# A change to a kernel

A Trainium2 kernel in raw Bass. Each change is traced through the code before it is run; then its result is given, and at the end why.

## The inputs

From the reference program:

~~~python
D_MODEL = 2048
BATCH = 1
SEQ = 256
DEPTH = 1
CHUNK = 64
H_A = 8
DK_A = 128
DV_A = 128
D_A = H_A * DK_A
H_B = 8
DH_B = 128
D_B = H_B * DH_B
N_PAST_CHUNKS = 8
BAND = N_PAST_CHUNKS + 1
REL_FUTURE = CHUNK - 1
REL_PAST = 2 * CHUNK - 1
N_REL = REL_FUTURE + REL_PAST + 1
D_FF = -(-8 * D_MODEL // (3 * 256)) * 256
N_IN = 4 * D_A + 3 * D_B + 2 * D_MODEL
EPS = 1e-6
N_MIXERS = 3
EXPAND = 2
D_INNER = EXPAND * D_MODEL
CHUNK_2 = 128
A_GROUPS = 8
A_GROUP_DIM = D_INNER // A_GROUPS
B_GROUPS = 8
B_GROUP_DIM = D_INNER // B_GROUPS
POOL_WINDOWS = (2, 4, 8, 16)
C_GROUPS = len(POOL_WINDOWS)
C_GROUP_DIM = D_INNER // C_GROUPS
_drawn_inputs = setup_inputs
def setup_inputs(seed=0):
    out = dict(first_inputs(seed))
    for name, value in second_inputs(seed + 1).items():
        if name != "x":
            out[name + "_2"] = value
    return out
def setup_inputs(seed=0):
    import zlib
    import numpy as np
    out = dict(_drawn_inputs(seed))
    spreads = {}
    factors = {'b_gate': 8.0,
     'norm_mix': 5.113,
     'norm_ffn': 15.246,
     'hgrn_lb_logits': 2.679,
     'hgrn_out_gain': 7.382,
     'q_gain': 8.0,
     'k_gain': 8.0,
     'rel_bias': 22.373,
     'a_v_gain_2': 59.624,
     'a_norm_2': 8.0,
     'a_b_s_2': 8.0}
    for name, (base, spread) in spreads.items():
        noise = np.random.default_rng([zlib.crc32(name.encode()), seed]).standard_normal(out[name].shape)
        drawn = base * np.exp(spread * noise) if base else spread * noise
        out[name] = __import__('jax').numpy.asarray(drawn.astype(out[name].dtype))
    for name, factor in factors.items():
        out[name] = (out[name] * factor).astype(out[name].dtype)
    return out
~~~

## The kernel

This version passes the check below. Parts that the changes do not touch are left out, as marked.

~~~python
from contextlib import ExitStack
import concourse.bass as bass
from concourse import mybir
ALU = mybir.AluOpType
ACT = mybir.ActivationFunctionType
F32 = mybir.dt.float32
F32R = mybir.dt.float32r
AX_X = mybir.AxisListType.X
P = 128
T = 256
TB = T // P
D = 2048
# ... lines 13 to 27 left out
NB = 512
UK = 2
RING = 4
LEVELS = 8
MASKED = 7
EXT = 384
MIXED = (2, 4, 6)
MIXED_FIRST = (4, 6)
MIXED_OUT = ((4, 8, 12, 16), (10, 14, 18))
# ... lines 37 to 42 stand in the diff
        self.first, self.stride = first, stride
        self.operand = operand
        self.pair = 2 * self.units
        assert self.pair % RING == 0
    def place(self, j):
        return (j // 2, j % 2) if self.form == "D" else (j % self.units, j // self.units)
class Chain:
    def __init__(self, eng, sem):
        self.eng, self.sem, self.base, self.step, self.at = eng, sem, 0, 0, 0
# ... lines 52 to 62 left out
def build(nc, x, w_in, b_gate, norm_mix, norm_ffn, lb_logits, out_gain, q_gain, k_gain, rel_bias,
# ... lines 64 to 66 left out
    with ctx:
# ... lines 68 to 79 left out
        raw = new("raw", [RING, UK, NB])
        w_hi = new("w_hi", [RING, UK, NB], F32R)
        w_lo = new("w_lo", [RING, UK, NB], F32R)
# ... lines 83 to 107 left out
        ax_two = at("ax_two", [UK, T], shared + 56 * KB)
# ... lines 109 to 116 left out
        a_two = at("a_two", [UK, T], shared + 56 * KB)
# ... lines 118 to 122 left out
        ff_hi = at("ff_hi", [PLACES, UK, T], a_at + 8 * KB, F32R)
        ff_lo = at("ff_lo", [PLACES, UK, T], a_at + 24 * KB, F32R)
# ... lines 125 to 127 left out
        y_hi = at("y_hi", [RING, UK, T], shared + 60 * KB, F32R)
        y_lo = at("y_lo", [RING, UK, T], shared + 68 * KB, F32R)
# ... lines 130 to 157 left out
        small = new("small", [64])
# ... lines 159 to 167 left out
        eps_c, gq_c = small[:, 0:1], small[:, 1:2]
        ssx, rx = small[:, 2:4], small[:, 4:6]
        mneg, psum_, rsum = small[:, 6:8], small[:, 8:10], small[:, 10:12]
        rv, rf = small[:, 12:14], small[:, 14:16]
        ssv = small[:, 16:32].rearrange("p (b g) -> p b g", b=TB)
        ssf = small[:, 32:40].rearrange("p (b g) -> p b g", b=TB)
        head_scale = small[:, 32:40]
        tot = small[:, 40:42]
        mpos = small[:, 42:44]
        ssx2 = small[:, 16:20].rearrange("p (b c) -> p b c", b=TB)
        r_tok = small[:, 44:46]
        head_sq = small[:, 16:16 + TB * H]
        r_x = at("r_x", [1, T], total_at)
        gp = ctx.enter_context(nc.psum_tensor("gp", [P, 2, 2, NB], F32))
        mx = ctx.enter_context(nc.psum_tensor("mx", [P, 4, NB], F32))
        turn_a, turn_b = mx[:, 2:4].rearrange("p a n -> p (a n)"), mx[:, 2:4].rearrange("p a (c t) -> p (a c) t", c=2)
        ext = nc.dram_tensor("ext", [H, EXT], F32, kind="Internal").ap()
        hankel = nc.dram_tensor("hankel", [H, P, T], F32, kind="Internal").ap()
        def sem(name):
            return ctx.enter_context(nc.semaphore(name))
# ... lines 188 to 193 stand in the diff
        op_ready = sem("op_ready")
        tile_turned = sem("tile_turned")
        tile_hi = sem("tile_hi")
        y_ready = sem("y_ready")
        scale_ready = sem("scale_ready")
        s_summed = sem("s_summed")
        s_hi_ready = sem("s_hi_ready")
# ... lines 201 to 211 left out
        z_done = sem("z_done")
# ... lines 213 to 296 left out
        S = [
            Segment(w_in, "T", 2, D, (0, NB), 2 * NB, a_op),
            Segment(w_in, "N", 1, D, (2 * DM, 2 * DM + NB), 2 * NB, a_op),
            Segment(w_in, "D", 1, D, (6 * DM, 6 * DM + NB), 2 * NB, a_op),
            Segment(w_in, "N", 1, D, (3 * DM, 3 * DM + NB), 2 * NB, a_op),
            Segment(w_in, "N", 2, D, (4 * DM, 4 * DM + NB), 2 * NB, a_op),
# ... lines 303 to 313 left out
        QF, IV, AV, G_IN, QK, GATES, PROJ_A, PROJ_B, OUT, FFN_IN, FFN_OUT, V_IN, UG_IN, Y_FIRST, Y_LAST = range(len(S))
        unit0, block0 = [0], [0]
        for s in S:
            unit0.append(unit0[-1] + s.steps * s.pair)
            block0.append(block0[-1] + s.steps * 2)
        OPS = {QF: DT, PROJ_A: H, PROJ_B: H, OUT: DT, FFN_IN: DT, V_IN: DT}
        ALONE = (QF, OUT, FFN_IN, V_IN)
# ... lines 321 to 325 left out
        TURN_M, TURN_H2, TURN_FF, TURN_H3, TURN_Y = 0, 4, 8, 8 + S[FFN_IN].steps, 12 + S[FFN_IN].steps
# ... lines 327 to 339 left out
        def mixed(k, i):
            if k == AV:
                return MIXED
            if k == FFN_OUT:
# ... lines 344 to 350 left out
        for k in (AV, FFN_IN, FFN_OUT, V_IN, UG_IN, Y_FIRST):
# ... lines 352 to 361 left out
        def tiles_ahead(k, i, j):
            ends_soon = isinstance(i, int) and i == S[k].steps - 1 and j >= S[k].pair - RING
            n = (j + RING) % S[k].pair
            if k == Y_LAST and not ends_soon:
                return Y_LAST, n % S[k].units * UK, j % RING
            if k == Y_FIRST and ends_soon:
                return Y_LAST, n * UK, j % RING
            if (k == Y_FIRST or k == UG_IN and ends_soon) and n % 2 == 0:
                return Y_FIRST, n // 2 * UK, n // 2 % PLACES
            if (k == FFN_OUT and not ends_soon or k == FFN_IN and ends_soon) and n % 2 == 0:
                return FFN_OUT, n // 2 * UK, place_of(i if k == FFN_OUT and j + RING == n else (i + 1) * (k == FFN_OUT), n // 2)
            return None
        def place_of(i, u):
# ... lines 375 to 380 stand in the diff
        block = ctx.enter_context(nc.Block())
        @block.sync
        def _(sp):
            def load_x(q):
                cols = slice(q * NB, (q + 1) * NB)
                for b in range(TB):
                    sp.dma_start(x_tok[:, b, cols], x[b * P:(b + 1) * P, cols]).then_inc(x_in[q], 16)
            load_x(0)
            def load(k, i):
                s = S[k]
                for j in range(s.pair):
                    if (k, i) == (0, 0) and j in (2, 4):
                        load_x(j // 2)
                        if j == 4:
# ... lines 395 to 400 stand in the diff
                    src = src.rearrange("(k p) n -> p k n", p=P)
                    if (k, i, j) == (0, 0, 0):
                        sp.dma_start(raw[:, 0, 0], src[:, 0]).then_inc(first_in, 16)
                        sp.dma_start(raw[:, 0, 1], src[:, 1]).then_inc(raw_in[0], 16)
                        continue
                    sp.dma_start(raw[:, j % RING], src).then_inc(raw_in[j % RING], 16)
            load(0, 0)
            with sp.Fori(1, S[0].steps) as i:
                load(0, i)
# ... lines 410 to 415 stand in the diff
            for n, (b, rows, count, cols) in enumerate(((0, rows_v, 1, slice(0, D // 2)), (0, rows_v, 2, slice(D // 2, D)),
                                                        (1, rows_v, 3, LAST_V), (1, rows_a, 1, LAST_A), (1, rows_v, 4, LAST_N))):
                sp.wait_ge(rows, count)
                sp.dma_start(out[b * P:(b + 1) * P, cols], x_tok[:, b, cols]).then_inc(out_done, 16)
            sp.wait_ge(out_done, 16 * 5)
        @block.gpsimd
        def _(pool):
            own = Chain(pool, gp_self)
# ... lines 424 to 479 left out
            pool.wait_ge(val_ready, 2)
            with pool.Fori(0, H) as h:
                pool.wait_ge(s_done, h + 1)
                pool.wait_ge(qk_copied, 8)
                pool.tensor_copy(q_head[:], g_a[:, 1, bass.ds(h, 1)].rearrange("p a t -> p (a t)")).then_inc(head_ready, 1)
                pool.wait_ge(exp_done, h + 1)
                pool.dma_start(hank[:], hankel[bass.ds(h, 1)].rearrange("a p t -> p (a t)")).then_inc(hank_in, 16)
# ... lines 487 to 492 stand in the diff
            with pool.Fori(0, G) as g:
                pool.wait_ge(sv_done, g + 1)
                pool.tensor_copy(v_one[:], v_g[:, bass.ds(g, 1)].rearrange("p a b n -> p (a b) n")).then_inc(v_one_in, 1)
            pool.wait_ge(unit_used, unit0[Y_FIRST])
            pool.dma_start(gain_fin[:, 0], final_norm.partition_broadcast(P)).then_inc(gain_in, 16)
# ... lines 498 to 507 stand in the diff
                        act.wait_ge(tile_hi, TURN_FF + (t + 1) // 4 + 1)
                    else:
                        act.wait_ge(y_ready, (t + 1) // 4 + 1)
                    act.activation(S[k].operand[0][:, place], (ff if k == FFN_OUT else y_all)[:, t:t + UK], ACT.Copy)
# ... lines 512 to 518 stand in the diff
                    if not (last and j >= s.pair - RING):
                        ahead(k, i, j)
                    if j % s.units == s.units - 1 and not (last and j == s.pair - 1):
                        b = j // s.units
                        act.wait_ge(unit_used, after(k, i, j + 1))
                        evac(i, b)
                    if mid is not None:
                        mid(i, j)
            def run(k, evac, per=0, final=False, mid=None, begin=0, end=None):
                steps = (S[k].steps if end is None else end) - final
# ... lines 529 to 541 left out
            act.activation(small[:, 62:63], eps_c, ACT.Copy)
            act.wait_ge(vec_ready, 1)
            def x_hi(g):
                act.wait_ge(turned, g + 1)
                for m in (2 * g, 2 * g + 1):
                    ins = act.activation(a_hi[:, m], mx[:, g % 4, (m % 2) * T:(m % 2 + 1) * T], ACT.Copy, scale=col(GAIN_MIX + m))
# ... lines 548 to 550 left out
            act.activation(w_hi[:, 0, 0], raw[:, 0, 0], ACT.Copy).then_inc(first_hi, 1)
            act.wait_ge(raw_in[0], 16)
            act.activation(w_hi[:, 0, 1], raw[:, 0, 1], ACT.Copy).then_inc(hi_ready, 1)
            x_hi(1)
            split(1, 16, None)
            x_hi(2)
            x_hi(3)
            split(2, 16, None)
            split(3, 16, None)
            act.sem_inc(o_copied, 1)
            act.sem_inc(exp_done, 1)
            def rms(dst, src, dim):
                return act.activation(dst, src, ACT.Sqrt, scale=1.0 / dim, bias=eps_c[0:dst.shape[0]])
            def x_squares(c):
# ... lines 565 to 568 left out
                act.sem_inc(x_squared, 1)
# ... lines 570 to 581 left out
            def x_sums_hi(i, j):
                if j in X_SUMS:
                    n = X_SUMS.index(j)
                    act.wait_ge(sx_summed, n + 1)
                    act.activation(sx_hi[:, n], sx_sum[:], ACT.Copy).then_inc(sx_hi_ready, 1)
            run(QF, none, mid=x_root, end=1)
# ... lines 588 to 606 left out
            def double_ahead(k, i, j):
                u, half = (j + RING) // 2, j % 2
                if u in mixed(k, i) and half == 1:
                    n = mixed(k, i).index(u)
# ... lines 611 to 614 left out
                    act.activation(t_of(k)[1][:], t_of(k)[0][:], ACT.Copy).then_inc(t_hi_ready, 1)
                    if k in (FFN_OUT, Y_FIRST):
                        act.wait_ge(sf_summed, sums_made(k, i, n))
                        act.activation(sf_hi[:], sf_sum[:], ACT.Copy).then_inc(sf_hi_ready, 1)
                else:
                    ahead(k, i, j)
            def parts(k, i):
                act.wait_ge(unit_used, after(k, i, last_unit(k, i) + 1))
                if not (isinstance(i, int) and dbl(k, i) == 0):
                    act.wait_ge(parts_read, dbl(k, i))
                act.activation(c_of(k)[:, 0], mx[:, 0], ACT.Copy)
                act.activation(c_of(k)[:, 1], mx[:, 1], ACT.Copy).then_inc(parts_copied, 1)
# ... lines 627 to 640 left out
            def second_out(i, half):
# ... lines 642 to 644 left out
                act.sem_inc(val_ready, 1)
                if half == 1:
                    act.sem_inc(parts_read, 1)
# ... lines 648 to 651 left out
            def cross_copy(h):
                act.wait_ge(prod_done, h * 3 + 4)
                act.wait_ge(pv_done, h + 1)
                act.activation(p_t[:, P:2 * P], mx[:, 3, 0:P], ACT.Copy).then_inc(cross_copied, 1)
            def out_copy(h):
                act.wait_ge(pv_done, h + 2)
                act.activation(q_a[:, h], mx[:, 3, T:2 * T], ACT.Copy).then_inc(o_copied, 1)
# ... lines 659 to 675 left out
            def qk_copy(n, r):
                act.wait_ge(qk_turned, 2 * n + r + 1)
                h0 = 4 * (n % 2) + 2 * r
                act.activation(g_a[:, 1 + n // 2, h0:h0 + 2].rearrange("p a t -> p (a t)"), mx[:, 2], ACT.Copy,
                               scale=(gq_c, vec[:, 1, K_GAIN:K_GAIN + 1])[n // 2]).then_inc(qk_copied, 1)
# ... lines 681 to 730 left out
            def attention(i, j):
# ... lines 732 to 737 left out
                if u == 2:
                    act.wait_ge(pt_done, h + 1)
                    act.activation(p_t[:], mx[:, 1, 0:3 * P], ACT.Copy).then_inc(pt_copied, 1)
                if u == 3:
                    act.wait_ge(pv_done, h + (H + 2))
                    act.activation(g_a[:, 1, bass.ds(h, 1)].rearrange("p a t -> p (a t)"), mx[:, 3, T:2 * T], ACT.Copy).then_inc(o_copied, 1)
# ... lines 744 to 748 left out
            act.wait_ge(unit_used, unit0[PROJ_A])
            act.wait_ge(o_copied, 2 * H + 1)
            for c in range(2):
                act.activation(a_hi[:, 4 * c:4 * c + 4], q_b[:, 4 * c:4 * c + 4], ACT.Copy).then_inc(op_hi, 4)
# ... lines 753 to 758 left out
            def merged_hi(n):
                act.wait_ge(tile_turned, TURN_M + n + 1)
                act.activation(m_hi[:, 4 * n:4 * n + 4], turn_b, ACT.Copy).then_inc(tile_hi, 1)
# ... lines 762 to 773 left out
            def squares(n):
# ... lines 775 to 778 left out
                if n == 3:
                    act.sem_inc(sq_ready, 1)
            def stat_hi(n, turn, gain):
# ... lines 782 to 784 left out
                if n:
                    act.wait_ge(op_ready, op0[FFN_IN if turn == TURN_H2 else V_IN] + 4 * n)
# ... lines 787 to 789 left out
            def mixed_hi(n, turn):
                act.wait_ge(s_summed, n + (3 if turn == TURN_H3 else 0))
                act.activation(s_hi[:, n - 1], s_sum[:], ACT.Copy).then_inc(s_hi_ready, 1)
            def residual(k, turn, gain):
# ... lines 794 to 796 left out
                def mid(i, j):
                    units = S[k].units
                    n = 2 * i + j // units - 1
                    if k == OUT and (i, j) == (0, 1):
                        merged_hi(3)
                    if j % units == 1 and n >= 0:
                        squares(n)
                    if j % units == 2 and n >= 0:
                        stat_hi(n, turn, gain)
                    if j % units == 5 and n >= 1:
                        mixed_hi(n, turn)
# ... lines 808 to 824 left out
            def ff_copy(i):
                act.wait_ge(tile_turned, i + (TURN_FF + 1))
                act.activation(ff[:, bass.ds(i * 4, 4)].rearrange("p a t -> p (a t)"), turn_a, ACT.Copy).then_inc(tile_hi, 1)
# ... lines 828 to 841 left out
            def rows_hi(n, j):
                if j == 0:
                    scaled_rows(FFN_OUT, n // 2, 0)
                if j == 1:
                    stat_hi(n, TURN_H3, GAIN_A)
                    scaled_rows(FFN_OUT, n // 2, 1)
# ... lines 848 to 856 left out
            def fo_first(i, j):
                if j == 3:
                    ff_copy(S[FFN_IN].steps - 1)
            def fo_second(i, j):
                rows_hi(0, j - 1)
            double_step(FFN_OUT, 0, None, fo_first)
            double_step(FFN_OUT, 1, None, fo_second)
            def v_first(i, j):
# ... lines 865 to 870 left out
                if j == 2:
                    act.wait_ge(ws_turned, 1)
                    act.activation(ws_t[:, 1].rearrange("p g n -> p (g n)"), mx[:, 0:2].rearrange("p a n -> p (a n)"),
                                   ACT.Copy).then_inc(ws_copied, 1)
            def v_out(i, half):
                dst = [v_g[:, bass.ds(i * 2 + half, 1), t].rearrange("p a n -> p (a n)") for t in range(TB)]
                for t, c in enumerate(((0, 3), (2, 1))[half]):
                    own.link(act.activation(dst[t], c_part[:, c], ACT.Gelu_apprx_tanh, scale=r_tok[:, t:t + 1]))
                if half == 1:
                    act.sem_inc(parts_read, 1)
# ... lines 881 to 891 left out
            act.sem_inc(sums, 1)
            def ug(i, half):
                for t, c in enumerate(((0, 3), (2, 1))[half]):
                    ins = act.activation(c_part[:, c], c_part[:, c], (ACT.Gelu_apprx_tanh, ACT.Silu)[half],
                                         scale=r_tok[:, t:t + 1])
                if half == 1:
                    ins.then_inc(ug_acted, 1)
            def sv_copy(g):
# ... lines 900 to 902 left out
                for c in range(4):
                    ins = act.activation(y_one[:, c], mx[:, c // 2, (c % 2) * T:(c % 2 + 1) * T], ACT.Copy,
                                         scale=vec[:, 0, bass.ds(g * 4 + (V_GAIN + c), 1)])
                ins.then_inc(sv_copied, 1)
            def w_copy(g):
                act.wait_ge(tile_turned, g + (TURN_Y + 1))
                act.activation(w_turned.rearrange("p a t -> p (a t)"), turn_a, ACT.Copy).then_inc(tile_hi, 1)
# ... lines 910 to 935 left out
            def block_squares(n):
                fin_square(n, 0)
                own.link(fin_square(n, 1))
                act.sem_inc(fin_squared, 1)
# ... lines 940 to 944 left out
            step(Y_LAST, 0, last_squares, last=True, mid=y_last)
            for t in range(TB):
                own.link(fin_square(3, t))
                act.sem_inc(fin_squared, 1)
                act.wait_ge(sums2, 4 + t)
                rms(rf[:, t:t + 1], tot[:, t:t + 1], D).then_inc(rstd_ready, 1)
            act.wait_ge(scale_ready, 3)
            act.activation(x_tok[:, 1, LAST_A], x_tok[:, 1, LAST_A], ACT.Copy, scale=rf[:, 1:2]).then_inc(rows_a, 1)
# ... lines 953 to 960 stand in the diff
                    hi, lo = S[k].operand
                    dve.tensor_tensor(lo[:, place], src, hi[:, place].bitcast(F32), ALU.subtract)
                dve.tensor_tensor(w_lo[:, slot], raw[:, slot], w_hi[:, slot], ALU.subtract).then_inc(lo_ready, 1)
            def ends(k, i, j):
                return k == OUT and (i, j) == (S[k].steps - 1, S[k].pair - 1)
            def step(k, i, evac, last=False, mid=None):
                s = S[k]
                for j in range(s.pair):
                    if not (last and j >= s.pair - RING):
                        if ends(k, i, j):
                            dve.wait_ge(unit_used, after(k, i, j + 1))
                            evac(i, 1)
                        split(j % RING, after(k, i, RING + j + 1), tiles_ahead(k, i, j))
                    if j % s.units == s.units - 1 and not ends(k, i, j) and not (last and j == s.pair - 1):
                        b = j // s.units
                        dve.wait_ge(unit_used, after(k, i, j + 1))
# ... lines 977 to 979 left out
            def run(k, evac, per=0, final=False, mid=None, begin=0, end=None):
                steps = (S[k].steps if end is None else end) - final
# ... lines 982 to 992 left out
            dve.memset(small[:, 0:1], EPS).then_inc(warm, 1)
            dve.memset(ones[:], 1.0).then_inc(warm, 1)
            dve.memset(gp[:, 0, 0, 0:1], 0.0).then_inc(bank_free[0], 1)
            dve.memset(gp[:, 1, 0, 0:1], 0.0).then_inc(bank_free[1], 1)
            dve.wait_ge(vec_t, 1)
            dve.tensor_copy(vec[:, 0, 0:DT], gp[:, 1, 0, 0:DT]).then_inc(vec_ready, 1)
# ... lines 999 to 1007 left out
            dve.tensor_tensor(w_lo[:, 0, 0], raw[:, 0, 0], w_hi[:, 0, 0], ALU.subtract).then_inc(first_lo, 1)
            dve.wait_ge(hi_ready, 1)
            dve.tensor_tensor(w_lo[:, 0, 1], raw[:, 0, 1], w_hi[:, 0, 1], ALU.subtract).then_inc(lo_ready, 1)
            x_lo(1)
            split(1, 2)
            x_lo(2)
            x_lo(3)
            split(2, 3)
            split(3, 4)
            dve.sem_inc(p_ready, 1)
            def scaled(dst, b, factors):
                dve.tensor_tensor(dst, gp[:, b].rearrange("p a (c t) -> p (a c) t", c=2), factors[:].broadcast_to([P, 4, T]),
                                  ALU.mult).then_inc(bank_free[b], 1)
            def channel_vectors():
# ... lines 1022 to 1026 left out
                dve.tensor_copy(vec[:, 0, DT:ROWS0], gp[:, 1, 0, DT:ROWS0])
                own.link(dve.tensor_copy(vec[:, 1, 0:ROWS1], gp[:, 1, 1, 0:ROWS1]))
                own.link(dve.tensor_scalar(gq_c, vec[:, 1, Q_GAIN:Q_GAIN + 1], DH ** -0.5, None, ALU.mult))
                dve.sem_inc(vec_ready, 1)
# ... lines 1031 to 1034 left out
            def bounds():
                dve.wait_ge(lb_exp, 1)
                own.link(dve.tensor_tensor(lbw[:, 0], lbw[:, 2], lbw[:, 3], ALU.add))
                own.link(dve.reciprocal(lbw[:, 1], lbw[:, 0]))
                own.link(dve.tensor_tensor(lbw[:, 4], lbw[:, 2], lbw[:, 1], ALU.mult))
                own.link(dve.tensor_scalar(lbw[:, 5], lbw[:, 4], -1.0, 1.0, ALU.mult, ALU.add))
            def x_inverse_(i, j):
# ... lines 1042 to 1044 left out
                if j == 5:
                    dve.wait_ge(x_squared, 2)
                    dve.tensor_reduce(ssx, ssx2, AX_X, ALU.add).then_inc(x_summed, 1)
# ... lines 1048 to 1051 left out
                if j == 6:
                    dve.wait_ge(x_rooted, 1)
                    own.link(dve.reciprocal(rx, rx))
                    own.link(dve.tensor_scalar(mpos, ssx, 1.0 / D, EPS, ALU.mult, ALU.add))
                    own.link(dve.tensor_tensor(mneg, rx, rx, ALU.mult))
                    own.link(dve.tensor_tensor(mneg, mneg, mpos, ALU.mult))
                    own.link(dve.tensor_scalar(mneg, mneg, -0.5, 1.5, ALU.mult, ALU.add))
# ... lines 1059 to 1071 left out
            run(QF, qf_first, mid=x_inverse_, end=1)
            def x_sums(i, j):
                if j in X_SUMS:
                    n = X_SUMS.index(j)
                    two = slice(UK * MIXED[n], UK * MIXED[n] + UK)
                    own.link(dve.tensor_tensor(ax_two[:], a_hi[:, two].bitcast(F32), a_lo[:, two].bitcast(F32), ALU.add))
                    a11, a21, a12, a22 = ax_two[:, 0, 0:P], ax_two[:, 0, P:T], ax_two[:, 1, 0:P], ax_two[:, 1, P:T]
                    own.link(dve.tensor_tensor(sx_sum[:, 0], a21, a22, ALU.add))
# ... lines 1080 to 1082 left out
                    dve.sem_inc(sx_summed, 1)
                if j - 1 in X_SUMS:
                    n = X_SUMS.index(j - 1)
                    dve.wait_ge(sx_hi_ready, n + 1)
                    own.link(dve.tensor_tensor(sx_lo[:, n], sx_sum[:], sx_hi[:, n].bitcast(F32), ALU.subtract))
                    dve.sem_inc(sx_ready, 1)
            run(QF, qf_out, mid=x_sums, begin=1)
            def decays(h, buf, part_):
# ... lines 1091 to 1103 left out
                if part_ == 1:
# ... lines 1105 to 1107 left out
                    dve.tensor_scalar(z[:, c3:T], scan[:, c3:T], scan[:, c3 - 1:c3], None, ALU.add)
                    own.link(dve.tensor_scalar(z[:, 0:c1], scan[:, 0:c1], scan[:, c1 - 1:c1], -1.0, ALU.subtract, ALU.mult))
                    dve.tensor_scalar(z[:, 0:c1], z[:, 0:c1], scan[:, c2 - 1:c2], None, ALU.add).then_inc(z_ready, 1)
            def sums_within(h):
                lf = f_a[:, bass.ds(h, 1)].rearrange("p a t -> p (a t)")
                for c in range(T // CHUNK):
                    c0, c1 = c * CHUNK, (c + 1) * CHUNK
                    ins = dve.tensor_tensor_scan(scan[:, c0:c1], ones[:, 0:CHUNK], lf[:, c0:c1], 0.0, ALU.mult, ALU.add)
                own.link(ins)
            def scores(h, b):
# ... lines 1118 to 1123 left out
                own.link(dve.tensor_reduce(dst, masked[:].rearrange("p l t -> p t l"), AX_X, ALU.add))
                dve.tensor_tensor(dst[0:CHUNK, CHUNK:P], dst[0:CHUNK, CHUNK:P],
                                  part8[0:CHUNK, MASKED * P:MASKED * P + CHUNK], ALU.add).then_inc(p_ready, 1)
            def weight_sums(k, i, n, j):
                slots = (j % RING, (j + 1) % RING)
                for q, slot in enumerate(slots):
                    use = (unit0[k] + RING + j + q) // RING + 1
                    dve.wait_ge(raw_in[slot], i * (16 * S[k].pair // RING) + 16 * use)
                if not (isinstance(i, int) and pairs(k, i, n) == 0):
                    dve.wait_ge(t_lo_ready, pairs(k, i, n))
                if k in (FFN_OUT, Y_FIRST):
                    if k == FFN_OUT:
# ... lines 1136 to 1138 left out
                    t = mixed(k, i)[n] * UK
                    f = ff if k == FFN_OUT else y_all
                    a11, a21, a12, a22 = f[:, t, 0:P], f[:, t, P:T], f[:, t + 1, 0:P], f[:, t + 1, P:T]
                    own.link(dve.tensor_tensor(sf_sum[:, 0], a21, a22, ALU.add))
                    dve.tensor_tensor(sf_sum[:, 2], a11, a21, ALU.subtract)
                    own.link(dve.tensor_tensor(sf_sum[:, 1], sf_sum[:, 0], a11, ALU.subtract))
                    dve.tensor_tensor(sf_sum[:, 3], a12, sf_sum[:, 1], ALU.subtract).then_inc(sf_summed, 1)
                (b11, b21), (b12, b22) = [[raw[:, slot, kk] for kk in range(UK)] for slot in slots]
                own.link(dve.tensor_tensor(t_of(k)[0][:, 0], b22, b12, ALU.subtract))
                dve.tensor_tensor(b12, b12, b11, ALU.subtract)
                own.link(dve.tensor_tensor(t_of(k)[0][:, 1], b11, t_of(k)[0][:, 0], ALU.add))
                dve.tensor_tensor(t_of(k)[0][:, 2], b21, t_of(k)[0][:, 1], ALU.subtract).then_inc(t_summed, 1)
            def double_ahead(k, i, j):
# ... lines 1152 to 1158 stand in the diff
                    if k in (FFN_OUT, Y_FIRST):
                        dve.wait_ge(sf_hi_ready, sums_made(k, i, mixed(k, i).index(u)))
                        dve.tensor_tensor(sf_lo[:], sf_sum[:], sf_hi[:].bitcast(F32), ALU.subtract).then_inc(sf_ready, 1)
            def parts(k, i):
                dve.wait_ge(parts_copied, dbl(k, i) + 1)
                dve.wait_ge(t_used, pairs(k, i, len(mixed(k, i))))
                own.link(dve.tensor_tensor(c_of(k)[:, 2], mx[:, 2], c_of(k)[:, 0], ALU.add))
                own.link(dve.tensor_tensor(c_of(k)[:, 3], mx[:, 3], c_of(k)[:, 2], ALU.add))
                own.link(dve.tensor_tensor(c_of(k)[:, 2], c_of(k)[:, 2], c_of(k)[:, 1], ALU.add))
                dve.tensor_tensor(c_of(k)[:, 1], c_of(k)[:, 3], c_of(k)[:, 1], ALU.add).then_inc(parts_added, 1)
            def whole(k, i, half):
                for m in range(TB):
                    if m == 0:
                        dve.wait_ge(z_done, 2 * dbl(k, i) + (half + 1))
                    else:
                        dve.wait_ge(unit_used, after(k, i, S[k].pair - 1 + half))
# ... lines 1175 to 1177 left out
                    ins = dve.tensor_tensor(c_of(k)[:, c], gp[:, half, m], c_of(k)[:, c], ALU.add)
                ins.then_inc(bank_free[half], 1)
            def rows_with_parts(k, i):
                for half in range(2):
                    for m in range(TB):
                        dve.wait_ge(parts_added, dbl(k, i) + 1)
                        xn = x_tok[:, m, (2 * i + half) * NB:(2 * i + half + 1) * NB]
                        ins = dve.tensor_tensor(xn, c_part[:, ((0, 2), (3, 1))[m][half]], xn, ALU.add)
                own.link(ins)
                dve.sem_inc(parts_read, 1)
            def rows_whole(k, i, half):
                for m in range(TB):
                    if m == 0:
                        dve.wait_ge(z_done, 2 * dbl(k, i) + (half + 1))
                    else:
                        dve.wait_ge(unit_used, after(k, i, S[k].pair - 1 + half))
                    xn = x_tok[:, m, (2 * i + half) * NB:(2 * i + half + 1) * NB]
                    ins = dve.tensor_tensor(xn, gp[:, half, m], xn, ALU.add)
                    if k == Y_FIRST:
                        own.link(ins)
                        dve.sem_inc(evac_v, 1)
                if k == Y_FIRST:
                    dve.sem_inc(bank_free[half], 1)
                else:
                    ins.then_inc(bank_free[half], 1)
            def double_step(k, i, head, mid):
                for j in range(S[k].pair):
                    if j == 0 and not (isinstance(i, int) and i == 0):
                        head(i - 1)
                    if j == last_unit(k, i):
                        parts(k, i)
                        if k in (FFN_OUT, Y_FIRST):
                            rows_with_parts(k, i)
                    sooner = k == FFN_IN and isinstance(i, int) and i == S[k].steps - 1
                    if j in (S[k].pair - 3, S[k].pair - 1 - sooner):
                        half = 0 if j == S[k].pair - 3 else 1
                        if k in (FFN_OUT, Y_FIRST):
# ... lines 1215 to 1219 left out
            def double_loop(k, begin, end, head, mid):
                with dve.Fori(begin, end) as i:
                    own.enter(i - begin, 2 * len(MIXED) + 3)
                    double_step(k, i, head, mid)
                    own.leave(end - begin)
            def no_mid(i, j):
                pass
            def hgrn_first(i, j):
                if j == 1:
                    dve.wait_ge(sig_ready, 2)
                    for h in range(H):
                        ins = dve.tensor_scalar(f_a[:, h], f_a[:, h], lbw[:, 5, h:h + 1], lbw[:, 4, h:h + 1], ALU.mult, ALU.add)
                    own.link(ins)
                if j == 2:
                    own.link(dve.tensor_scalar(keys[:], f_a, -1.0, 1.0, ALU.mult, ALU.add))
# ... lines 1235 to 1258 left out
            def qk_sums(i, b):
                dve.wait_ge(qk_squared, 2 * i + b + 1)
                dve.tensor_reduce(head_scale, by_head(qk_tok[:]), AX_X, ALU.add).then_inc(qk_summed, 1)
# ... lines 1262 to 1282 left out
            def norms(i, j):
                if j == 1:
                    dve.wait_ge(sq_ready, 1)
                    dve.tensor_reduce(head_sq, wide[:].rearrange("p a (t d) -> p (a t) d", d=DH), AX_X, ALU.add).then_inc(ms_done, 1)
# ... lines 1287 to 1334 left out
            def proj_a(i, b):
                ga = gate_block(i, b)
                dve.tensor_tensor(ga, gp[:, b], ga, ALU.mult).then_inc(bank_free[b], 1)
            def proj_b(i, b):
                ga, gb = gate_block(i, b), gate_block(i + 2, b)
                own.link(dve.tensor_tensor(gb, gp[:, b], gb, ALU.mult))
                dve.sem_inc(bank_free[b], 1)
                own.link(dve.tensor_tensor(ga, ga, gb, ALU.add))
                dve.sem_inc(evac_v, 1)
# ... lines 1344 to 1373 left out
            def residual(k, turn, gain):
# ... lines 1375 to 1380 left out
                def mid(i, j):
                    units = S[k].units
                    n = 2 * i + j // units - 1
                    if k == OUT and (i, j) == (0, 2):
                        merged_lo(3)
                    if j % units == 3 and n >= 0:
                        stat_lo(n, turn, gain)
                    if j % units == 6 and n >= 1:
                        mixed_lo(n, turn)
                return evac, mid
            def mean_square(r):
                dve.wait_ge(sq_ready, 2 + r)
                own.link(dve.tensor_reduce(tot, ssf, AX_X, ALU.add))
                dve.sem_inc(sums2, 1)
# ... lines 1395 to 1411 left out
            def product(i):
                dve.wait_ge(silu_made, i + 1)
                dve.wait_ge(tile_turned, i + TURN_FF)
                dve.wait_ge(bank_free[1], freed(FFN_IN, i + 1))
# ... lines 1416 to 1450 left out
            def ug_first(i, j):
                if j == 3:
                    dve.wait_ge(sums, 1)
                    own.link(dve.tensor_reduce(tot, ssv, AX_X, ALU.add))
                    dve.sem_inc(sums2, 1)
# ... lines 1456 to 1485 left out
            def fin(i, b):
                for t in range(TB):
                    xf = x_tok[:, t, (2 + b) * NB:(3 + b) * NB]
                    own.link(dve.tensor_tensor(xf, gp[:, b, t], xf, ALU.add))
                    dve.sem_inc(evac_v, 1)
                dve.sem_inc(bank_free[b], 1)
# ... lines 1492 to 1510 left out
            def last_sum(t):
                xf = x_tok[:, t, LAST_N]
                own.link(dve.tensor_tensor(xf, gp[:, 1, t], xf, ALU.add))
                dve.sem_inc(evac_v, 1)
                own.link(dve.tensor_tensor(scaled_last, xf, gain_fin[:, 0, LAST_N], ALU.mult))
                dve.wait_ge(fin_squared, 4 + t)
                own.link(dve.tensor_reduce(tot[:, t:t + 1], ssf[:, t], AX_X, ALU.add))
                dve.sem_inc(sums2, 1)
# ... lines 1519 to 1527 left out
            dve.wait_ge(unit_used, after(Y_LAST, 0, S[Y_LAST].pair))
            last_sum(1)
            dve.sem_inc(scale_ready, 1)
# ... lines 1531 to 1533 left out
        def _(pe):
            def unit(k, i, j, rows=None):
                s = S[k]
                hi, lo = s.operand
                b, u, slot = j // s.units, j % s.units, j % RING
                first_unit = isinstance(i, int) and (k, i, j) == (0, 0, 0)
                pe.wait_ge(first_lo if first_unit else lo_ready, after(k, i, j + 1))
                for kk in range(UK):
                    if first_unit and kk == 1:
                        pe.wait_ge(lo_ready, 1)
                    t = u * UK + kk
                    first = u == 0 and kk == 0
                    last = u == s.units - 1 and kk == UK - 1
                    for m in range(4 if s.form == "T" else 2) if rows is None else rows:
                        for p, (wp, ap) in enumerate(((w_hi, hi), (w_hi, lo), (w_lo, hi))):
                            if s.form == "T":
                                out_ = gp[:, b, m // 2, (m % 2) * T:(m % 2 + 1) * T]
                                stat, mov = wp[:, slot, kk, m * P:(m + 1) * P], ap[:, t, :]
                                start = first and m % 2 == 0 and p == 0
                            else:
                                out_ = gp[:, b, m, :]
                                stat = ap[:, slot, kk, m * P:(m + 1) * P] if k == Y_LAST else ap[:, t, m * P:(m + 1) * P]
                                mov = wp[:, slot, kk, :]
                                start = first and p == 0
                            ins = pe.matmul(out_, stat, mov, start=start, stop=last and p == 2, skip_group_check=True)
                if rows != (0,):
                    ins.then_inc(unit_used, 1)
                elif j == s.pair - 1:
                    ins.then_inc(first_rows, 1)
            def step(k, i, mid, end=None):
                s = S[k]
                for j in range(s.pair if end is None else end):
                    if j % s.units == 0:
                        b = j // s.units
                        pe.wait_ge(bank_free[b], i + (block0[k] // 2 + 1))
                    if k in OPS:
                        pe.wait_ge(op_ready, op0[k] + (j % s.units + 1) * UK)
                    unit(k, i, j)
                    if mid is not None:
                        mid(i, j)
            def run(k, mid=None, begin=0, end=None):
                end = S[k].steps if end is None else end
                if end - begin == 1:
                    step(k, begin, mid)
                    return
                with pe.Fori(begin, end) as i:
                    step(k, i, mid)
            pe.wait_ge(warm, 2)
            def keep_warm(n):
                for _ in range(n):
                    pe.matmul(mx[:, 3, 0:P], ones[:], ones[:], start=True, stop=True, skip_group_check=True)
# ... lines 1585 to 1588 left out
            pe.transpose(gp[:, 1, 0, 0:DT], vec_rows[0:DT, 0], ident[0:DT, 0:DT]).then_inc(vec_t, 1)
# ... lines 1590 to 1599 left out
            def turn_vectors():
                pe.wait_ge(vec_in, 16 * 7)
                pe.wait_ge(vec_ready, 1)
                pe.transpose(gp[:, 1, 0, 0:ROWS0], vec_rows[0:ROWS0, 0], ident[0:ROWS0, 0:ROWS0])
                pe.transpose(gp[:, 1, 1, 0:ROWS1], vec_rows[0:ROWS1, 1], ident[0:ROWS1, 0:ROWS1]).then_inc(vec_t, 1)
            turn_in(0)
            keep_warm(8)
            for credit in (prod_done, pv_done, s_done, sv_done):
                pe.sem_inc(credit, 1)
            def three(out_, stat, mov, start, stop):
                for p, (sp_, mp) in enumerate(((0, 0), (1, 0), (0, 1))):
                    ins = pe.matmul(out_, stat[sp_], mov[mp], start=start and p == 0, stop=stop and p == 2,
                                    skip_group_check=True)
                return ins
            def operand(k, i, u, kk, m):
                if k == FFN_OUT:
                    return [x_[:, place_of(i, u), kk, m * P:(m + 1) * P] for x_ in (ff_hi, ff_lo)]
# ... lines 1617 to 1622 stand in the diff
                    slot = (2 * u + half) % RING
# ... lines 1624 to 1629 stand in the diff
                                        u == 0 and kk == 0, u == end and kk == UK - 1)
                        if u == end and m == 0:
                            ins.then_inc(z_done, 1)
                    ins.then_inc(unit_used, 1)
                    mid(i, 2 * u + half)
            def shared_banks(k, i):
                if isinstance(i, int) and i == 0:
                    if k == AV:
# ... lines 1638 to 1640 left out
                    elif k == FFN_OUT:
# ... lines 1642 to 1651 left out
                elif k == FFN_IN:
                    pe.wait_ge(tile_hi, i + TURN_FF)
                elif k == FFN_OUT:
# ... lines 1655 to 1660 left out
            def mixed_pair(k, i, u, mid):
                n = mixed(k, i).index(u)
                first, last = n == 0, n == len(mixed(k, i)) - 1
                s0, s1 = 2 * u % RING, (2 * u + 1) % RING
                a11, a12, a22 = [operand(k, i, u, kk, m) for kk, m in ((0, 0), (1, 0), (1, 1))]
                if k in (FFN_OUT, Y_FIRST):
                    s1_, s2_, s3_, s4_ = [[x_[:, q] for x_ in (sf_hi, sf_lo)] for q in range(4)]
                else:
                    s1_, s2_, s3_, s4_ = [[x_[:, MIXED.index(u), q] for x_ in ((sx_hi, sx_lo) if k == AV else (s_hi, s_lo))]
                                      for q in range(4)]
                wt = lambda slot, kk: [w_[:, slot, kk] for w_ in (w_hi, w_lo)]
# ... lines 1672 to 1674 left out
                pe.wait_ge(lo_ready, after(k, i, 2 * u + 1))
                three(mx[:, 0], a11, wt(s0, 0), first, last)
                three(gp[:, 0, 0], a12, wt(s0, 1), False, False).then_inc(unit_used, 1)
                mid(i, 2 * u)
                pe.wait_ge(lo_ready, after(k, i, 2 * u + 2))
                if k in (FFN_OUT, Y_FIRST):
                    pe.wait_ge(sf_ready, sums_made(k, i, n))
                three(mx[:, 1], s1_, wt(s1, 0), first, last)
                three(gp[:, 1, 0], s4_, wt(s1, 1), False, False).then_inc(unit_used, 1)
# ... lines 1684 to 1686 left out
                three(gp[:, 0, 1], a22, tt(2), False, False).then_inc(t_used, 1)
                mid(i, 2 * u + 1)
            def double_step(k, i, mid):
                for u in range(S[k].units):
                    if k in OPS:
                        pe.wait_ge(op_ready, op0[k] + (u + 1) * UK)
                    (mixed_pair if u in mixed(k, i) else plain_pair)(k, i, u, mid)
            def x_spread_(i, j):
# ... lines 1695 to 1700 left out
                if j == 9:
                    pe.wait_ge(x_inverse, 1)
                    pe.matmul(mx[:, 2, 0:T], ones[:], scan[:], start=True, stop=True, skip_group_check=True).then_inc(x_spread, 1)
                if j == 6:
                    pe.wait_ge(vec_ready, 2)
            run(QF, mid=x_spread_, end=1)
# ... lines 1707 to 1712 left out
            def level_products(h, b, buf):
# ... lines 1714 to 1718 left out
                pe.matmul(part8[:, 0:P], key_head[buf][:, tb], q_a[:, bass.ds(h, 1), tb].rearrange("p a t -> p (a t)"),
                          start=True, stop=True, skip_group_check=True)
                for l in range(MASKED - 1):
                    pe.matmul(part8[:, (l + 1) * P:(l + 2) * P], decay[buf][:, l, tb], decay[buf][:, l, tb],
                              start=True, stop=True, skip_group_check=True)
                c0 = b * P
                pe.matmul(part8[0:CHUNK, MASKED * P:MASKED * P + CHUNK], decay[buf][:, LEVELS - 2, c0:c0 + CHUNK],
                          decay[buf][:, LEVELS - 2, c0 + CHUNK:c0 + P], start=True, stop=True,
                          skip_group_check=True).then_inc(prod_done, 1)
            def values(h):
                pe.wait_ge(v_ready, h + 1)
                pe.wait_ge(o_copied, h + 1)
                pe.matmul(mx[:, 3, T:2 * T], v_head[:, 0], p_t[:, 0:T], start=True, stop=False, skip_group_check=True)
                pe.matmul(mx[:, 3, T + P:2 * T], v_head[:, 1], p_t[:, T:3 * P], start=False, stop=True,
                          skip_group_check=True).then_inc(pv_done, 1)
            def values_by_token(h):
                pe.wait_ge(v_ready, h + 1)
                pe.wait_ge(o_copied, h + 1)
                pe.matmul(mx[:, 3, T:T + P], p_t[:, 0:P], v_head[:, 0], start=True, stop=True, skip_group_check=True)
                pe.matmul(mx[:, 3, T + P:2 * T], p_t[:, P:2 * P], v_head[:, 0], start=True, stop=False, skip_group_check=True)
                pe.matmul(mx[:, 3, T + P:2 * T], p_t[:, 2 * P:3 * P], v_head[:, 1], start=False, stop=True,
                          skip_group_check=True).then_inc(pv_done, 1)
# ... lines 1741 to 1744 left out
            def hgrn(i, j):
# ... lines 1746 to 1750 left out
                if u == 4:
                    level_products(h, 1, b)
                    pe.wait_ge(o_copied, h + 1)
                    pe.matmul(mx[:, 3, 0:P], decay[b][:, LEVELS - 1, 0:P], decay[b][:, LEVELS - 1, P:T], start=True,
                              stop=True, skip_group_check=True).then_inc(prod_done, 1)
# ... lines 1756 to 1786 left out
            def attention(i, j):
                h, u = (i - 2) * 4 + j // 4, j % 4
                if u == 0:
# ... lines 1790 to 1797 left out
                    pe.matmul(s_[:, P:3 * P], q_head[:, P:T], kh, start=True, stop=True,
                              skip_group_check=True).then_inc(s_done, 1)
# ... lines 1800 to 1836 left out
            def turn_ff(i):
                pe.wait_ge(parts_added, dbl(FFN_IN, i + 1))
                pe.wait_ge(parts_read, dbl(FFN_IN, i + 1))
# ... lines 1840 to 1934 left out
~~~

## The check

Each version is built for the chip and then run in the instruction-level simulator with its race detector on. The run must end, and the outputs must be finite and agree with the reference within bounds. A version can fail by a data race, a semaphore race, a deadlock, NaN or inf, wrong values, a read of memory that it has not written, or a refusal by the build. The simulator fills memory that was never written with NaN and refuses most reads of bytes that still belong to an earlier tile.

## Change 1, to the kernel above

~~~diff
--- before.py
+++ after.py
@@ -37,6 +37,7 @@
 MIXED_V = (6,)
 MIXED_Y = (4, 8, 12)
 PLACES = 3
+ADDED = (7, 11, 15)
 class Segment:
     def __init__(self, weights, form, steps, rows, first, stride, operand):
         self.w, self.form, self.steps, self.units = weights, form, steps, rows // (UK * P)
@@ -188,6 +189,8 @@
         raw_in = [sem(f"raw_in{s}") for s in range(RING)]
         hi_ready = sem("hi_ready")
         lo_ready = sem("lo_ready")
+        neg_ready = sem("neg_ready")
+        lo_added = [sem(f"lo_added{n}") for n in range(len(ADDED))]
         unit_used = sem("unit_used")
         bank_free = [sem(f"bank_free{i}") for i in range(2)]
         op_hi = sem("op_hi")
@@ -375,6 +378,8 @@
             return (i * S[FFN_OUT].units + u) % PLACES
         def sums_made(k, i, n):
             return (len(MIXED_OUT[0] + MIXED_OUT[1]) if k == Y_FIRST else (0, len(MIXED_OUT[0]))[i]) + n + 1
+        def added(k, unit):
+            return k == FFN_IN and unit in ADDED
         X_SUMS = (2, 6, 11)
         def after(k, i, units):
             return i * S[k].pair + (unit0[k] + units)
@@ -395,6 +400,12 @@
                             load_x(3)
                     if (k, i) != (0, 0) or j >= RING:
                         sp.wait_ge(lo_ready, after(k, i, j + 1 - RING))
+                    if added(k, j - RING):
+                        sp.wait_ge(lo_added[ADDED.index(j - RING)], i * 16 + 16)
+                    if k == FFN_IN and j == RING - 1 and i > 0:
+                        sp.wait_ge(lo_added[-1], i * 16)
+                    if (k, i, j) == (FFN_OUT, 0, RING - 1):
+                        sp.wait_ge(lo_added[-1], 16 * S[FFN_IN].steps)
                     u, half = s.place(j)
                     c = s.first[half]
                     src = s.w[u * UK * P:(u + 1) * UK * P, bass.ds(i * s.stride + c, NB)]
@@ -410,6 +421,10 @@
             for k in range(1, len(S)):
                 if S[k].steps == 1:
                     load(k, 0)
+                    continue
+                if k in (FFN_IN, FFN_OUT):
+                    for i in range(S[k].steps):
+                        load(k, i)
                     continue
                 with sp.Fori(0, S[k].steps) as i:
                     load(k, i)
@@ -487,6 +502,10 @@
                 head_values(h, 1)
             pool.wait_ge(op_ready, op0[FFN_IN] + DT)
             pool.dma_start(ws_raw[:], a_w_s.rearrange("g p q -> p g q")).then_inc(ws_in, 16)
+            for i in range(S[FFN_IN].steps):
+                for n, unit in enumerate(ADDED):
+                    pool.wait_ge(neg_ready, i * len(ADDED) + (n + 1))
+                    pool.dma_start(w_lo[:, unit % RING].bitcast(F32), raw[:, unit % RING], accum_op=ALU.add).then_inc(lo_added[n], 16)
             pool.wait_ge(ws_turned, 1)
             pool.dma_start(bs_all[:].rearrange("p g n -> p (g n)"), a_b_s.partition_broadcast(P)).then_inc(bs_in, 16)
             pool.wait_ge(sums, 1)
@@ -498,10 +517,12 @@
         @block.scalar
         def _(act):
             own = Chain(act, act_self)
-            def split(slot, use, used, tiles=None):
+            def split(slot, use, used, tiles=None, by_dma=False):
                 act.wait_ge(raw_in[slot], use)
                 if used is not None:
                     act.wait_ge(unit_used, used)
+                if by_dma:
+                    act.activation(w_lo[:, slot], raw[:, slot], ACT.Copy, scale=-1.0).then_inc(neg_ready, 1)
                 if tiles is not None:
                     k, t, place = tiles
                     if k == FFN_OUT:
@@ -512,7 +533,8 @@
                 act.activation(w_hi[:, slot], raw[:, slot], ACT.Copy).then_inc(hi_ready, 1)
             def ahead(k, i, j):
                 n = unit0[k] + RING + j
-                split(j % RING, i * (16 * S[k].pair // RING) + 16 * (n // RING + 1), after(k, i, j + 1), tiles_ahead(k, i, j))
+                split(j % RING, i * (16 * S[k].pair // RING) + 16 * (n // RING + 1), after(k, i, j + 1), tiles_ahead(k, i, j),
+                      added(k, j + RING))
             def step(k, i, evac, last=False, mid=None):
                 s = S[k]
                 for j in range(s.pair):
@@ -953,8 +975,11 @@
         @block.vector
         def _(dve):
             own = Chain(dve, dve_self)
-            def split(slot, n, tiles=None):
+            def split(slot, n, tiles=None, by_dma=False):
                 dve.wait_ge(hi_ready, n)
+                if by_dma:
+                    dve.sem_inc(lo_ready, 1)
+                    return
                 if tiles is not None:
                     k, t, place = tiles
                     src = (ff if k == FFN_OUT else y_all)[:, t:t + UK]
@@ -1152,7 +1177,7 @@
                 u, half = (j + RING) // 2, j % 2
                 if u in mixed(k, i) and half == 0:
                     weight_sums(k, i, mixed(k, i).index(u), j)
-                split(j % RING, after(k, i, RING + j + 1), tiles_ahead(k, i, j))
+                split(j % RING, after(k, i, RING + j + 1), tiles_ahead(k, i, j), added(k, j + RING))
                 if u in mixed(k, i) and half == 1:
                     dve.wait_ge(t_hi_ready, pairs(k, i, mixed(k, i).index(u) + 1))
                     dve.tensor_tensor(t_of(k)[2][:], t_of(k)[0][:], t_of(k)[1][:].bitcast(F32), ALU.subtract).then_inc(t_lo_ready, 1)
@@ -1617,6 +1642,22 @@
                 if k == Y_FIRST:
                     return [x_[:, u % PLACES, kk, m * P:(m + 1) * P] for x_ in (ff_hi, ff_lo)]
                 return [x_[:, UK * u + kk, m * P:(m + 1) * P] for x_ in (a_hi, a_lo)]
+            def added_unit(k, i, u, half):
+                slot = (2 * u + half) % RING
+                for m in range(TB):
+                    for kk in range(UK):
+                        for stat in operand(k, i, u, kk, m):
+                            pe.matmul(gp[:, half, m], stat, w_hi[:, slot, kk], start=False, stop=False, skip_group_check=True)
+            def added_low(k, i, u, half):
+                slot, end = (2 * u + half) % RING, S[k].units - 1
+                pe.wait_ge(lo_added[ADDED.index(2 * u + half)], i * 16 + 16)
+                for m in range(TB):
+                    for kk in range(UK):
+                        ins = pe.matmul(gp[:, half, m], operand(k, i, u, kk, m)[0], w_lo[:, slot, kk], start=False,
+                                        stop=u == end and kk == UK - 1, skip_group_check=True)
+                    if u == end and m == 0:
+                        ins.then_inc(z_done, 1)
+                return ins
             def plain_pair(k, i, u, mid):
                 end = S[k].units - 1
                 for half in range(2):
@@ -1624,6 +1665,12 @@
                     if u == 0:
                         pe.wait_ge(bank_free[half], freed(k, i))
                     pe.wait_ge(lo_ready, after(k, i, 2 * u + half + 1))
+                    if added(k, 2 * u + half):
+                        added_unit(k, i, u, half)
+                        ins = added_low(k, i, u, half)
+                        ins.then_inc(unit_used, 1)
+                        mid(i, 2 * u + half)
+                        continue
                     for m in range(TB):
                         for kk in range(UK):
                             ins = three(gp[:, half, m], operand(k, i, u, kk, m), [w_[:, slot, kk] for w_ in (w_hi, w_lo)],
~~~

### Trace

1. The hunks in order.
- `ADDED = (7, 11, 15)`: FFN_IN units. All fall in slot 3, since 7, 11 and 15 mod 4 are 3.
- Semaphores `neg_ready` and `lo_added[0..2]`; predicate `added`.
- Sync: three waits before loads into `raw`; FFN_IN and FFN_OUT loads unrolled.
- Pool: a loop of waits on `neg_ready` and accumulating DMAs `raw[:, 3]` into `w_lo[:, 3]`.
- Scalar: `split` may write `w_lo[:, slot]` with scale -1.0; `ahead` passes the flag.
- Vector: `split` may skip its subtraction and do only `dve.sem_inc(lo_ready, 1)`; `double_ahead` passes the flag.
- Tensor: `added_unit`, `added_low` and a branch in `plain_pair`.

2. Shapes and steps. FFN_IN has 2048 rows, so 8 unit pairs and `pair` 16. D_FF is 5632, so 11 steps of 512 columns if the form covers one block per half. Form D gives units 7, 11, 15 as u = 3, 5, 7 with half 1. The mixed sets are (2, 4, 6) or (4, 6), so the added units go through `plain_pair`. `weight_sums` changes `raw` in slot 1 for those pairs. Slot 3 is not altered by it.

3. Is the arithmetic right, or does -raw + raw give zero? `w_lo` is F32R, so the Scalar write rounds: it holds -hi. The DMA adds raw through an F32 view and leaves raw - hi, the wanted low part. The result is not rounded again to F32R, but the difference is small in significant bits. Whether the builder demands a rounding writer for a matmul's F32R operand is not visible. Source and destination are both F32 in view, so there is no cast, and accumulation from Pool is the form that the Trainium skill's "DMA: Bandwidth & Descriptors" allows.

4. Is the accumulate ordered against other accesses to `w_lo[:, 3]`? Scalar writes after `act.wait_ge(unit_used, used)`, which for unit 7 is the use of unit 3. `then_inc(neg_ready, 1)` is on that activation. Pool waits 1, 2, 3 in step 0, then 4, 5, 6, and 31, 32, 33 in the last. PE waits `lo_added[n]` for 16, 32 up to 176. One DMA per semaphore is in flight: the next for unit 7 comes a step later, behind unit_used of this one. These waits close it.

5. Is `raw[:, 3]` kept until the DMA has read it? Loads j = 11 and 15 wait for `lo_added[0]` and `lo_added[1]` at `i * 16 + 16`. Unit 15 is overwritten by the next step's j = 3, which waits `lo_added[-1]` at `i * 16`: 16 for i = 1, correct. After step 10 the FFN_OUT load j = 3 waits 176. All three are covered.

6. Can the new Pool waits lock up? PE at unit 7 of step 0 needs the DMA, behind `pool.wait_ge(op_ready, op0[FFN_IN] + DT)`. If the last operand tiles came from hooks at j of 7 or more, this would hang. The first FFN_IN step's hooks are left out, so nothing is proved. The residual hooks run stat work at offsets 2 and 3, which would come before that unit if the first step follows the same shape. Pool's `ws_turned` wait and later DMA move to after the loop; the DMA's consumers are in UG_IN and Y_FIRST.

7. PE groups. Units 7 and 11 add six matmuls per m with start False; unit 15 sets stop on kk = 1 and increments `z_done` on m = 0. The final m = 1 matmul carries `unit_used`. Two `z_done` increments per step remain, one per half. The counts hold. The hi matmuls do not need `w_lo`, and `lo_ready` for the unit follows `hi_ready`.

8. Tiles skipped by the early return in Vector's `split`: `tiles_ahead` for FFN_IN returns tiles only with `ends_soon`, j of 12 or more. Added units arise at j = 3, 7, 11. Nothing is dropped.

9. `lo_ready` increments. For unit 6, Vector issues `tensor_tensor(...).then_inc(lo_ready, 1)` on `w_lo[:, 2]`. For unit 7 it then does `dve.wait_ge(hi_ready, n)` and `dve.sem_inc(lo_ready, 1)`. Does the bare increment wait for the subtraction to end? The Trainium skill's "PSUM — Partial Sum Buffer" says that a sequencer-only increment may fire while the preceding engine instruction is still in flight, because only dispatch is awaited. Existing code guards such increments: `own.link(ins)` precedes `dve.sem_inc(parts_read, 1)`, and likewise `sums2` and `evac_v`. No link stands here.

10. Does the wait on `hi_ready` supply the order by another route? Unit 7's `w_hi` needs raw slot 3 loaded, whose load waited for unit 3's `lo_ready`, and unit_used for units 0 to 3. None of these depends on unit 6's subtraction. Scalar does not wait on Vector's unit 6 either. An intervening link in a Vector `mid` hook at j = 2 is possible, but those FFN_IN hooks are partly left out; the same would be needed at j = 6 and 10 for units 10 and 14, in every step.

11. Consequence with numbers, base B = `after(FFN_IN, i, 0)`. Before unit 6's completion `lo_ready` is B + 6. PE waits B + 7 for unit 6. Either the subtraction or unit 7's bare increment may bring B + 7. In the second case PE reads `w_lo[:, 2]` unfinished. In usual timing Scalar's two 1024-element copies for unit 7 come later than the subtraction, so values would probably be right, yet no semaphore orders the two increments. The Sync wait for B + 7 before reloading slot 2 has the same ambiguity.

12. Weighing. The DMA waits, buffer reuse, PSUM flags and counts hold on the printed lines. The open places are the hidden hooks and the F32R producer rule. The one traced fault is the unlinked increment of `lo_ready`, first met at unit 7 of FFN_IN step 0; a detector that follows completion order should report a wait that two different increments can meet, with the read of `w_lo[:, 2]` as its consequence. The forecast is a semaphore race.

Verdict before the run: it fails with a semaphore race (chance of passing: 35 in 100).

### Result

The version failed with a semaphore race.

~~~text
SemaphoreRace: DVE (I-6556) increments semaphore 105:lo_ready from 251 to 252 and is not ordered after SP (I-881)'s wait for it >= 251, which can be met by DVE (I-6554) (incremented it to 251) and also by this update: on hardware the wait may pass after either.
~~~

## Trying a fix

Steps 9 to 11 found this: DVE's I-6554 is a subtraction that brings `lo_ready` to 251, I-6556 the bare `sem_inc` to 252. SP's I-881 waits for 251, likely before slot 2's reload. The bare increment must first wait for the preceding count.

~~~diff
--- before.py
+++ after.py
@@ -979,4 +979,5 @@
                 dve.wait_ge(hi_ready, n)
                 if by_dma:
+                    dve.wait_ge(lo_ready, n - 1)
                     dve.sem_inc(lo_ready, 1)
                     return
~~~

Both counters advance once per unit, so `n - 1` is exactly the count left by the preceding subtraction. Waiting for it puts every bare increment, for units 7, 11 and 15 in all steps, behind that completion, and the Vector engine waits only on its own earlier work, so no cycle arises. The remaining risks are the unrounded F32R words that the DMA leaves and a second fault in the new DMA waits. A pass is more likely than not. Chance of passing: 73 in 100.

The patched version passed the check.

The run confirms that this wait removes the reported race and that neither the F32R accumulate nor the new DMA waits fail this check; the patched version was not run on a chip. The patch cures the fault: each added unit's bare increment now follows the preceding subtraction's completion. It gives up only Vector's freedom to run past that subtraction at these units. The printed lines show no other place to mend, since `neg_ready` rides on an activation.

## Why change 1 failed

The deciding rule is in the Trainium skill's "PSUM — Partial Sum Buffer": a sequencer-only increment waits for earlier instructions to be dispatched, while an engine-attached one fires on completion. In the passing kernel every split increment sat on a subtraction, so the counts of `lo_ready` came in the order of the finished work. A chip could read unfinished low parts or overwritten weights, though usual timing may hide it (not run).

The trace in hindsight. Step 9 decided it, with steps 10 and 11 showing no other route that orders the two increments. Step 12's "first met at unit 7 of FFN_IN step 0" is not shown by the message. Unit 7 would need a base of 244, while the segments before FFN_IN seem to have pairs of 16 or 8, which makes its base a multiple of 8, so 252 likely is base 240 plus 12, unit 11; the segment lines that would settle this are left out. The patched version keeps the Pool waits of step 6 and the F32R accumulate of step 3, so neither doubt was a fault in this check. Step 6 rested on left-out hooks.

To carry over. When a change replaces a computing instruction by a bare `sem_inc` on a counting semaphore, look at each wait that counts the previous increment, attached to an engine instruction on the same queue. Where each increment adds 1, as here, a bare increment that such a wait does not count must be ordered after that wait, or after the increments that the wait counted. Here the second was reached by a wait on the previous count; attaching the new increment to a later engine instruction of the same queue is another way.
